# A change to a kernel

A Trainium2 kernel in raw Bass. Each change is traced through the code before it is run; then its result is given, and at the end why.

## The inputs

From the reference program:

~~~python
D_MODEL = 1024
BATCH = 1
SEQ = 256
DEPTH = 2
CHUNK = 64
N_A_LAYERS = DEPTH // 2
N_B_LAYERS = DEPTH - N_A_LAYERS
MIX_WIDTH = D_MODEL
MEM_TOKENS = 256
MEM_HEADS = 4
MEM_WIDTH = D_MODEL // 4
MEM_HEAD_DIM = MEM_WIDTH // MEM_HEADS
A_WIDTH = MIX_WIDTH - MEM_WIDTH
A_HEADS = 4
A_HEAD_DIM = A_WIDTH // A_HEADS
A_CONV = 4
B_HEAD_DIM = 64
B_HEADS = A_WIDTH // B_HEAD_DIM
B_WIDTH = B_HEADS * B_HEAD_DIM
BAND_CHUNKS = 9
BAND = BAND_CHUNKS * CHUNK
KV_PAD = BAND - CHUNK
MAX_REL = 128
REL_SIZE = MAX_REL + CHUNK
D_FF = ((8 * D_MODEL // 3 + 127) // 128) * 128
FFN_CONV = 3
A_IN = 4 * A_WIDTH + 2 * A_HEADS + MEM_WIDTH
B_IN = B_WIDTH + MEM_WIDTH
EPS = 1e-6
D_FF_2 = 2816
N_NORMS = 6
HEAD_DIM = 64
CONV_CH = 512
CONV_K = 31
SWA_HQ = 8
SWA_HKV = 2
SWA_G = SWA_HQ // SWA_HKV
WINDOW = 128
BLK = 128
FOX_H = 16
AB_IN = 2 * CONV_CH + SWA_HQ * HEAD_DIM + 2 * SWA_HKV * HEAD_DIM
AB_OUT = CONV_CH + SWA_HQ * HEAD_DIM
FOX_IN = 3 * FOX_H * HEAD_DIM + FOX_H
NEG = -1e30
def setup_inputs(seed=0):
    out = dict(first_inputs(seed))
    for name, value in second_inputs(seed + 1).items():
        if name != "x":
            out[name + "_2"] = value
    return out
def setup_inputs(seed=0):
    import zlib
    import numpy as np
    out = dict(_drawn_inputs(seed))
    spreads = {}
    factors = {'a_conv_b': 5.126, 'ffn_conv_b': 3.146, 'conv_ln_b_2': 3.628}
    for name, (base, spread) in spreads.items():
        noise = np.random.default_rng([zlib.crc32(name.encode()), seed]).standard_normal(out[name].shape)
        drawn = base * np.exp(spread * noise) if base else spread * noise
        out[name] = __import__('jax').numpy.asarray(drawn.astype(out[name].dtype))
    for name, factor in factors.items():
        out[name] = (out[name] * factor).astype(out[name].dtype)
    return out
~~~

## The kernel

This version passes the check below. Parts that the changes do not touch are left out, as marked.

~~~python
from contextlib import ExitStack
import concourse.bass as bass
from concourse import mybir
F32 = mybir.dt.float32
F32R = mybir.dt.float32r
BF16 = mybir.dt.bfloat16
ALU = mybir.AluOpType
ACT = mybir.ActivationFunctionType
AXX = mybir.AxisListType.X
P = 128
D = 1024
NCH = D // P
SEQ = 256
NTB = SEQ // P
HALF = 512
RING = 10
SLOTE = 1056
EPS = 1e-6
DFF = 2816
FW = 256
STEPS = DFF // FW
LAST = STEPS - 1
FCH = DFF // P
# ... lines 24 to 28 left out
DH = 64
# ... lines 30 to 41 left out
CAUSAL = 3 * P
GATES = 2 * A_HEADS
NARROW = 264
GROUPS = {"M0": (0, 4, 512), "M1": (4, 4, 512), "GQ": (8, 2, NARROW), "VO0": (10, 4, 512), "VO1": (14, 4, 512),
          "QK0": (18, 4, 512), "QK1": (22, 4, 512), "QK2": (26, 4, 512), "VO2": (30, 4, 512),
          "KV0": (108, 4, 512), "KV1": (112, 4, 512), "KV2": (116, 4, 512), "BIN0": (120, 4, 512), "BIN1": (124, 4, 512),
          "ABG": (268, 4, 512), "ABU": (272, 4, 512), "ABQ": (276, 4, 512), "ABK": (280, 2, 256),
          "FVB": (422, 2, NARROW), "FVA": (424, 2, NARROW), "FV0": (426, 4, 512),
          "FP0": (430, 4, 512), "FP1": (434, 4, 512), "FP2": (438, 4, 512), "FP3": (442, 4, 512)}
# ... lines 51 to 64 stand in the diff
OUT = {"a": (34, [6, 7, 0, 1, 2, 3, 4, 5], 2), "band": (128, [0, 1, 2, 3, 4, 5, 6, 7], 4),
       "swa": (282, [4, 5, 6, 7, 0, 1, 2, 3], 4), "fox": (446, [0, 1, 2, 3, 4, 5, 6, 7], 4)}
EVENTS = ["a", 0, "band", 1, 2, "swa", 3, 4, "fox", 5]
EV = {name: n for n, name in enumerate(EVENTS)}
POST = 4
FINAL = EV[1]
FREED = {}
def count_releases():
    n = 0
    for name in ORDER:
        a, ns, _ = GROUPS[name]
        for t in range(a, a + ns - 1):
# ... lines 77 to 93 stand in the diff
PARAM_TILES = 5
C_MIX, C_FFN, C_KV, C_FINAL, C_ACW, C_ACB, C_AHG = 0, 16, 32, 40, 48, 96, 108
C_NG2, C_LNG, C_LNB = 128, 224, 228
C_FCW = [256, 384]
C_FCB = [256 + 66, 384 + 66]
C_CW, C_CB = 512, 636
NORMS = {"a": (1, 1, 0, C_MIX), 0: (2, 2, 1, C_FFN), "kv": (3, 3, 2, C_KV), "band": (3, 4, 2, C_MIX + 8),
# ... lines 101 to 122 left out
def build(nc, x, mem, norm_mix_g, norm_ffn_g, a_w_in, a_gate_b, a_conv_w, a_conv_b, a_head_g, a_w_out,
# ... lines 124 to 128 left out
    with ctx:
        def sb(name, shape, dt=F32):
            return ctx.enter_context(nc.sbuf_tensor(name, shape, dt))
        def sem(name):
            return ctx.enter_context(nc.semaphore(name))
        w_hi = sb("w_hi", [P, RING, SLOTE], F32R)
        with nc.sbuf_tensor("raw", [P, RING, SLOTE], F32) as raw:
            pass
        w_lo = sb("w_lo", [P, RING, SLOTE], F32R)
        x_tok = sb("x_tok", [P, NTB, D])
# ... lines 139 to 146 stand in the diff
        qk = sb("qk", [P, 16, SEQ])
        vals = sb("vals", [P, NTB * D])
        mk = sb("mk", [P, 2, MCH, SEQ])
        mv = sb("mv", [P, 2, NTB, MCH * P])
        p_sb = sb("p_sb", [P, 2, 2 * 512])
        pt_sb = sb("pt_sb", [P, 2, 2 * 512])
        gpad = sb("gpad", [P, 2, 2 + SEQ])
        junk = sb("junk", [P, D], BF16)
        ident = sb("ident", [P, P])
        mean_c = sb("mean_c", [P, P])
        turn8 = sb("turn8", [P, P])
# ... lines 158 to 164 stand in the diff
        gate_b = sb("gate_b", [P, GATES])
        fox_b = sb("fox_b", [P, FOX_H])
        sink = sb("sink", [P, SWA_HQ])
        sink8 = sb("sink8", [P, SWA_HQ])
# ... lines 169 to 179 left out
        rx = sb("rx", [P, NTB])
        ssh = sb("ssh", [P, NTB, 2])
# ... lines 182 to 184 left out
        with nc.sbuf_tensor("aux", [P, B_HEADS * CAUSAL], F32) as aux:
# ... lines 186 to 206 left out
        hg = qk[:, 0:8, :].rearrange("p (b c) t -> p b (c t)", b=NTB)
        qm = qk[:, 14:16, :]
        sqv = tk[:, :, :].rearrange("p b (c t) -> p (b c) t", c=2)
        rstd_c = qk[:, 5, :]
        def diag(j):
            if j < 16:
                return qk[:, 8 + j // 2, j % 2 * P:(j % 2 + 1) * P]
# ... lines 214 to 220 stand in the diff
        hid_t = [p_sb[:, b, FW:2 * FW] for b in range(NTB)]
        gu_t = [p_sb[:, b, 0:2 * FW] for b in range(NTB)]
        gate_cv = [p_sb[:, b, 512:768].rearrange("p (k t) -> p k t", k=2) for b in range(NTB)]
        gate_f = [p_sb[:, b, 768:1024].rearrange("p (k t) -> p k t", k=2) for b in range(NTB)]
        hid_f = [pt_sb[:, b, 0:FW].rearrange("p (k t) -> p k t", k=2) for b in range(NTB)]
# ... lines 226 to 233 stand in the diff
            if kind == "mem0":
                return mem_out[:, part, c - ACH, :]
            return act_parts[:, part, c, :]
        def slot_size(t):
            return 4 * NARROW if t in NARROW_SLOTS else 2 * HALF
# ... lines 239 to 244 stand in the diff
        place, before = {}, {}
        for phase, ways in WAYS.items():
            for n, way in enumerate(ways):
                earlier = [k for k in range(n) if ways[k] == way]
                place[PAIR0[phase] + n] = two[way]
                before[PAIR0[phase] + n] = PAIR0[phase] + earlier[-1] + 1 if earlier else 0
        landed = [sem(f"landed{r}") for r in range(RING)]
        hi_done = sem("hi_done")
        lo_done = sem("lo_done")
        w_tm = sem("w_tm")
        w_dn = sem("w_dn")
        pj_full = [sem(f"pj_full{b}") for b in range(NTB)]
        pj_free = [sem(f"pj_free{b}") for b in range(NTB)]
        t_full = [sem(f"t_full{b}") for b in range(NTB)]
        t_free = [sem(f"t_free{b}") for b in range(NTB)]
        acc_full = sem("acc_full")
# ... lines 261 to 263 left out
        x_upd = sem("x_upd")
        x_fin = sem("x_fin")
        sq_x = sem("sq_x")
        std_x = sem("std_x")
        rx_done = sem("rx_done")
        sq_h = sem("sq_h")
        sum_h = sem("sum_h")
# ... lines 271 to 276 stand in the diff
        ff_cp = [sem(f"ff_cp{b}") for b in range(NTB)]
        ff_cv = [sem(f"ff_cv{b}") for b in range(NTB)]
        ident_ready = sem("ident_ready")
# ... lines 280 to 347 left out
        def cols(c0, c=0, n=1):
            return par[:, c0 + c:c0 + c + n]
        @block.sync
        def _(sp):
            def slot_free(t):
# ... lines 353 to 359 stand in the diff
                a, ns, n = GROUPS[name]
                k, v = NCH // ns, by_rows(w)
                for i in range(ns):
                    slot_free(a + i)
                    sp.dma_start(raw[:, (a + i) % RING, 0:k * n].rearrange("p (k n) -> p k n", k=k),
                                 v[:, i * k:(i + 1) * k, n0:n0 + n]).then_inc(landed[(a + i) % RING], 16)
            def out_rows(phase, w):
                first, order, _ = OUT[phase]
                for i, c in enumerate(order):
                    slot_free(first + i)
# ... lines 370 to 388 stand in the diff
            for b in range(NTB):
                sp.dma_start(x_tok[:, b, :], x[0, b * P:(b + 1) * P, :]).then_inc(x_in[b], 16)
            group("M1", mem_w_kv[1], 0)
# ... lines 392 to 396 left out
            sp.wait_ge(tabr_ready, 1)
            sp.dma_start(tab_dram, tabr).then_inc(tab_out, 16)
            group("VO2", a_w_in[0], 2 * A_WIDTH + 2 * HALF)
            out_rows("a", a_w_out[0])
            def load_relb():
                sp.wait_ge(acc_full, 4 * EV["a"] + 4)
                sp.wait_ge(tab_out, 16)
# ... lines 404 to 417 left out
            out_rows("swa", ab_w_out_2[0])
            def swap_keys():
                for b in range(NTB):
                    sp.wait_ge(t_free[b], TI["ABK"] + 1)
                sp.dma_start(kswap[0:64, :], qk[64:128, 4, :]).then_inc(kswap_in, 16)
                sp.dma_start(kswap[64:128, :], qk[0:64, 4, :]).then_inc(kswap_in, 16)
            ffn(3, ffn_w_gate_2[0, 1], 0, ffn_w_up_2[0, 1], 0, ffn_w_down_2[0, 1], {0: swap_keys})
            ffn(4, ffn_w_gate_2[1, 0], 0, ffn_w_up_2[1, 0], 0, ffn_w_down_2[1, 0])
            for name, n0 in (("FVB", 2824), ("FVA", 2560), ("FV0", 2048)):
                group(name, fox_w_in_2[0], n0)
            fv = by_rows(fox_w_in_2[0])
            for m in range(4):
                for i in range(4):
                    t = GROUPS[f"FP{m}"][0] + i
                    slot_free(t)
                    dst = raw[:, t % RING, 0:2 * HALF].rearrange("p (k n) -> p k n", k=2)
                    for part in range(2):
                        n0 = part * D + m * SEQ
                        sp.dma_start(dst[:, :, part * SEQ:(part + 1) * SEQ], fv[:, 2 * i:2 * i + 2, n0:n0 + SEQ]).then_inc(landed[t % RING], 16)
            out_rows("fox", fox_w_out_2[0])
            ffn(5, ffn_w_gate_2[1, 1], 0, ffn_w_up_2[1, 1], 0, ffn_w_down_2[1, 1])
            for b in range(NTB):
                for half in range(2):
                    sp.wait_ge(x_upd, 4 * EV[5] + 2 * b + half + 1)
                    sp.dma_start(out[0, b * P:(b + 1) * P, half * HALF:(half + 1) * HALF],
                                 x_tok[:, b, half * HALF:(half + 1) * HALF]).then_inc(stored, 16)
# ... lines 444 to 538 left out
        def _(act):
            split = [0]
            def splits(upto):
                while split[0] <= min(upto, SLOTS - 1):
                    t = split[0]
                    act.wait_ge(landed[t % RING], LANDED[t])
                    n = slot_size(t)
                    nc.scalar.copy(w_hi[:, t % RING, 0:n], raw[:, t % RING, 0:n]).then_inc(hi_done, 1)
                    split[0] += 1
            def fetch_table(function):
                nc.scalar.activation(fetch[:, :], eps[:, 0:1], function)
            def moment_x(ni, b):
# ... lines 551 to 554 left out
                else:
                    act.wait_ge(x_upd, 4 * (ni - 1 if ni <= N_FINAL else ni - 2) + 2 * b + 2)
                nc.scalar.activation(junk[:, :], x_tok[:, b, :], ACT.Square, accum_out=ssx[:, b:b + 1]).then_inc(sq_x, 1)
                act.wait_ge(sq_x, 2 * ni + b + 1)
                nc.scalar.activation(ssx[:, b:b + 1], ssx[:, b:b + 1], ACT.Sqrt, bias=eps[:, 0:1], scale=1.0 / D).then_inc(std_x, 1)
            def moment_h(e, b):
# ... lines 561 to 571 stand in the diff
            def normed_hi(key, b):
                idx, inst, ni, col = NORMS[key]
                for half in range(2):
                    act.wait_ge(xt_full, 4 * idx + 2 * b + half + 1)
                    for c in range(4 * half, 4 * half + 4):
                        nc.scalar.activation(act_part(0, c, b), acc[b][half][:, c % 4 * P:(c % 4 + 1) * P], ACT.Copy,
                                             scale=cols(col, c)).then_inc(ah, 1)
            def arrive(e, key, table):
                first = OUT[EVENTS[e]][0] + NCH if EVENTS[e] in OUT else FFN_AT[EVENTS[e]] + 6 * STEPS
# ... lines 581 to 596 left out
            def rx_ready(key, b):
                act.wait_ge(rx_done, 2 * NORMS[key][2] + b + 1)
            def whole(name, b):
# ... lines 600 to 656 stand in the diff
                return nc.scalar.activation(tk[:, b, 0:n], pj[b][:, at:at + n], ACT.Copy, scale=rx[:, b:b + 1])
            def to_values(b, at, lo, n):
                return nc.scalar.activation(vtok[:, b, at:at + n], pj[b][:, lo:lo + n], ACT.Copy, scale=rx[:, b:b + 1])
            def turned(name, dst, b, n):
                act.wait_ge(t_full[b], TI[name] + 1)
                nc.scalar.copy(dst, tb[b][:, 0:n * P].rearrange("p (k t) -> p k t", k=n)).then_inc(t_free[b], 1)
            def exps(phase, n):
# ... lines 664 to 669 left out
                for half in range(2):
                    src = place[g][:, half * 512:] if kind[:3] in ("mem", "ban") else s_sb[:, g % 2, half * 512:]
                    for b, (lo, hi) in enumerate(cuts(kind)):
                        c = 2 * half + b
                        ins = nc.scalar.activation(p_sb[:, g % 2, half * 512 + lo:half * 512 + hi], src[:, lo:hi], ACT.Exp,
                                                   bias=sm[:, c:c + 1], scale=DH ** -0.5, accum_out=sm[:, 4 + c:5 + c])
# ... lines 676 to 953 left out
        def _(dve):
            chain = [0]
            split = [0]
            def step(ins):
                chain[0] += 1
                ins.then_inc(dve_step, 1)
                dve.wait_ge(dve_step, chain[0])
            def splits(upto):
                while split[0] <= min(upto, SLOTS - 1):
                    t = split[0]
                    dve.wait_ge(hi_done, t + 1)
                    r, n = t % RING, slot_size(t)
                    nc.vector.tensor_tensor(w_lo[:, r, 0:n], raw[:, r, 0:n], w_hi[:, r, 0:n], ALU.subtract).then_inc(lo_done, 1)
                    split[0] += 1
            def root_x(ni, b):
                dve.wait_ge(std_x, 2 * ni + b + 1)
                nc.vector.reciprocal(rx[:, b:b + 1], ssx[:, b:b + 1]).then_inc(rx_done, 1)
            def rx_ready(key, b):
                dve.wait_ge(rx_done, 2 * NORMS[key][2] + b + 1)
            def normed_lo(key, b):
                idx, inst, ni, col = NORMS[key]
                for half in range(2):
                    dve.wait_ge(ah, 16 * inst + 8 * b + 4 * half + 4)
                    for c in range(4 * half, 4 * half + 4):
                        nc.vector.scalar_tensor_tensor(out=act_part(1, c, b), in0=acc[b][half][:, c % 4 * P:(c % 4 + 1) * P],
                                                       scalar=cols(col, c), in1=act_part(0, c, b), op0=ALU.mult,
                                                       op1=ALU.subtract).then_inc(al, 1)
            def rows(half):
                return slice(half * HALF, (half + 1) * HALF)
            def residual(e, b):
                p = e - POST
# ... lines 985 to 997 stand in the diff
                    for half in range(2):
                        nc.vector.scalar_tensor_tensor(out=x_tok[:, b, rows(half)], in0=hg[:, b, rows(half)], scalar=rs[:, b:b + 1],
                                                       in1=x_tok[:, b, rows(half)], op0=ALU.mult, op1=ALU.add).then_inc(x_upd, 1)
            def final_norm(b):
                root_x(N_FINAL, b)
                dve.wait_ge(rx_done, 2 * N_FINAL + b + 1)
                dve.wait_ge(x_upd, 4 * FINAL + 2 * b + 2)
                dve.wait_ge(gain_in, 16)
                for half in range(2):
                    nc.vector.scalar_tensor_tensor(out=x_tok[:, b, rows(half)], in0=x_tok[:, b, rows(half)], scalar=rx[:, b:b + 1],
                                                   in1=post_g[:, rows(half)], op0=ALU.mult, op1=ALU.mult).then_inc(x_fin, 1)
            def arrive(e, key):
                first = OUT[EVENTS[e]][0] + NCH if EVENTS[e] in OUT else FFN_AT[EVENTS[e]] + 6 * STEPS
                ni = NORMS[key][2]
                for b in range(NTB):
# ... lines 1013 to 1018 left out
                    if b == 0:
                        splits(first + 3)
                root_x(ni, 1)
# ... lines 1022 to 1086 stand in the diff
                                             tb[b][:, at * P:(at + n) * P].rearrange("p (k t) -> p k t", k=n))
            def scores(phase, n):
                kind, h, _ = PAIRS[phase][n]
                g = PAIR0[phase] + n
# ... lines 1091 to 1459 left out
        def _(pe):
            def mm(dst, a, w, start, stop):
                return nc.tensor.matmul(dst, a, w, start=start, stop=stop, skip_group_check=True)
            def slot_ready(t):
                pe.wait_ge(lo_done, t + 1)
            def whole_slot(t, k):
                n = slot_size(t) // k
                return [w[:, t % RING, 0:k * n].rearrange("p (k n) -> p k n", k=k) for w in (w_hi, w_lo)]
            def project(name, b):
                a, ns, n = GROUPS[name]
                per = NCH // ns
                if GI[name]:
                    pe.wait_ge(pj_free[b], GI[name])
                for k in range(NCH):
                    t = a + k // per
                    if k % per == 0:
                        slot_ready(t)
                    hi, lo = whole_slot(t, per)
                    mm(pj[b][:, 0:n], act_part(0, k, b), hi[:, k % per, :], k == 0, False)
                    mm(pj[b][:, 0:n], act_part(0, k, b), lo[:, k % per, :], False, False)
                    ins = mm(pj[b][:, 0:n], act_part(1, k, b), hi[:, k % per, :], False, k == NCH - 1)
                    if b and k % per == per - 1 and k < NCH - 1:
                        ins.then_inc(w_tm, 1)
                ins.then_inc(pj_full[b], 1)
            def first_project(name, b, key, mid=None):
                a, ns, n = GROUPS[name]
                per, inst = NCH // ns, NORMS[key][1]
                if GI[name]:
                    pe.wait_ge(pj_free[b], GI[name])
                for k in range(NCH):
                    if k % per == 0:
                        slot_ready(a + k // per)
                    hi, lo = whole_slot(a + k // per, per)
                    pe.wait_ge(ah, 16 * inst + 8 * b + k + 1)
                    mm(pj[b][:, 0:n], act_part(0, k, b), hi[:, k % per, :], k == 0, False)
                    mm(pj[b][:, 0:n], act_part(0, k, b), lo[:, k % per, :], False, False)
                if mid:
                    mid()
                for k in range(NCH):
                    hi, lo = whole_slot(a + k // per, per)
                    pe.wait_ge(al, 16 * inst + 8 * b + k + 1)
                    ins = mm(pj[b][:, 0:n], act_part(1, k, b), hi[:, k % per, :], False, k == NCH - 1)
                    if b and k % per == per - 1 and k < NCH - 1:
                        ins.then_inc(w_tm, 1)
                ins.then_inc(pj_full[b], 1)
            def turn(name, b, n, src=None):
                pe.wait_ge(pj_free[b], GI[name] + 1)
                if TI[name]:
                    pe.wait_ge(t_free[b], TI[name])
                src = tk[:, b, :] if src is None else src
                for c in range(n):
                    ins = nc.tensor.transpose(tb[b][:, c * P:(c + 1) * P], src[:, c * P:(c + 1) * P], ident[:, :])
                ins.then_inc(t_full[b], 1)
            def turn_x(key, b):
                idx = NORMS[key][0]
                for half in range(2):
                    if idx == 1:
                        pe.wait_ge(x_in[b], 16)
                    elif idx - 2 == FINAL:
                        pe.wait_ge(x_fin, 2 * b + half + 1)
                    else:
                        pe.wait_ge(x_upd, 4 * (idx - 2) + 2 * b + half + 1)
                    for c in range(4):
                        ins = nc.tensor.transpose(acc[b][half][:, c * P:(c + 1) * P],
# ... lines 1524 to 1539 stand in the diff
                            end = s == LAST and k == 1
                            mm(acc[b][half], h_hi, hi[:, half, :], s == 0 and k == 0, False)
                            mm(acc[b][half], h_hi, lo[:, half, :], False, False)
                            ins = mm(acc[b][half], h_lo, hi[:, half, :], False, end)
                            if end:
                                ins.then_inc(acc_full, 1)
# ... lines 1546 to 1578 stand in the diff
                    c, t = order[i], first + i
                    slot_ready(t)
                    ready(c, b)
                    hi, lo = whole_slot(t, 2)
# ... lines 1583 to 1585 left out
                    for half in range(2):
# ... lines 1587 to 1589 left out
                        if end:
                            ins.then_inc(acc_full, 1)
                    if b and not end:
                        ins.then_inc(w_dn, 1)
# ... lines 1594 to 1969 left out
~~~

## The check

Each version is built for the chip and then run in the instruction-level simulator with its race detector on. The run must end, and the outputs must be finite and agree with the reference within bounds. A version can fail by a data race, a semaphore race, a deadlock, NaN or inf, wrong values, a read of memory that it has not written, or a refusal by the build. The simulator fills memory that was never written with NaN and refuses most reads of bytes that still belong to an earlier tile.

## Change 1, to the kernel above

~~~diff
--- before.py
+++ after.py
@@ -51,14 +51,17 @@
 FFN_AT = [42, 136, 202, 290, 356, 454]
 SLOTS = 520
 for f in range(6):
-    for s in range(STEPS):
-        GROUPS[(f, s)] = (FFN_AT[f] + 6 * s, 4, 512)
-def steps(f):
-    return [(f, s) for s in range(STEPS)]
+    GROUPS[("ffn", f)] = (FFN_AT[f], 4, 512)
+def gate_slots(f, s):
+    return FFN_AT[f] + 4 + 6 * (s - 1)
+def down_slots(f, s):
+    return gate_slots(f, s + 1) + 4 if s < LAST else FFN_AT[f] + 64
+def later(f, s):
+    return LAST * f + s
 NARROW_SLOTS = {a + i for a, ns, n in GROUPS.values() if n == NARROW for i in range(ns)}
-ORDER = ["M0", "M1", "GQ", "VO0", "VO1", "QK0", "QK1", "QK2", "VO2"] + steps(0) + \
-        ["KV0", "KV1", "KV2", "BIN0", "BIN1"] + steps(1) + steps(2) + ["ABG", "ABU", "ABQ", "ABK"] + steps(3) + steps(4) + \
-        ["FVB", "FVA", "FV0", "FP0", "FP1", "FP2", "FP3"] + steps(5)
+ORDER = ["M0", "M1", "GQ", "VO0", "VO1", "QK0", "QK1", "QK2", "VO2"] + [("ffn", 0)] + \
+        ["KV0", "KV1", "KV2", "BIN0", "BIN1"] + [("ffn", 1)] + [("ffn", 2)] + ["ABG", "ABU", "ABQ", "ABK"] + [("ffn", 3)] + [("ffn", 4)] + \
+        ["FVB", "FVA", "FV0", "FP0", "FP1", "FP2", "FP3"] + [("ffn", 5)]
 GI = {name: n for n, name in enumerate(ORDER)}
 TI = {name: n for n, name in enumerate(g for g in ORDER if g not in
                                        ("VO0", "VO1", "VO2", "KV2", "ABG", "FVB", "FVA", "FV0"))}
@@ -77,17 +80,24 @@
             n += 1
             FREED[t] = ("tm", n)
         FREED[a + ns - 1] = ("pj", GI[name] + 1)
+        if name[0] == "ffn":
+            for s in range(1, STEPS):
+                for part in range(2):
+                    t = gate_slots(name[1], s) + 2 * part
+                    n += 1
+                    FREED[t] = ("tm", n)
+                    FREED[t + 1] = ("gu", 2 * later(name[1], s) - 1 + part)
     n = 0
     for e, name in enumerate(EVENTS):
         slots = [OUT[name][0] + i for i in range(NCH)] if name in OUT else \
-            [FFN_AT[name] + 6 * s + 4 + k for s in range(STEPS) for k in range(2)]
+            [down_slots(name, s) + k for s in range(STEPS) for k in range(2)]
         for t in slots[:-1]:
             n += 1
             FREED[t] = ("dn", n)
         FREED[slots[-1]] = ("acc", 4 * e + 4)
 count_releases()
 def split_in_two(t):
-    return any(a <= t < a + 6 * STEPS and (t - a) % 6 < 4 for a in FFN_AT) or 430 <= t < 446
+    return any(a <= t < a + 4 for a in FFN_AT) or 430 <= t < 446
 LANDED = []
 for t in range(SLOTS):
     LANDED.append((LANDED[t - RING] if t >= RING else 0) + (32 if split_in_two(t) else 16))
@@ -139,8 +149,9 @@
         act_parts = sb("act_parts", [P, 2, NCH, SEQ], F32R)
         with nc.sbuf_tensor("tk", [P, NTB, HALF], F32) as tk:
             pass
-        hid_parts = sb("hid_parts", [P, 2, 2, SEQ], F32R)
-        hid_last = sb("hid_last", [P, 2, 2, P], F32R)
+        hid_even = sb("hid_even", [P, 2, 2, SEQ], F32R)
+        hid_odd = sb("hid_odd", [P, 2, 2, SEQ], F32R)
+        rstd = sb("rstd", [P, SEQ])
         with nc.sbuf_tensor("post_g", [P, D], F32) as post_g:
             pass
         mem_out = sb("mem_out", [P, 2, MCH, SEQ], F32R)
@@ -158,7 +169,6 @@
         tri = sb("tri", [P, 2 * P])
         causal = sb("causal", [P, CAUSAL])
         dist = sb("dist", [P, CAUSAL])
-        diag_end = sb("diag_end", [P, P])
         fetch = sb("fetch", [P, 1])
         eps = sb("eps", [P, 2])
         par = sb("par", [P, PARAM_TILES * P])
@@ -214,7 +224,7 @@
             if j < 30:
                 at = (j - 16) // 7 * D + P + (j - 16) % 7 * P
                 return vals[:, at:at + P]
-            return diag_end[:, :]
+            return turn8[:, :]
         vaug = vals[:, 0:NTB * A_HEADS * VA].rearrange("p (b h e) -> p b h e", b=NTB, h=A_HEADS)
         vtok = vals[:, :].rearrange("p (b f) -> p b f", b=NTB)
         gate_t = [p_sb[:, b, 0:FW] for b in range(NTB)]
@@ -226,8 +236,15 @@
         conv_gate = [p_sb[:, b, 0:HALF] for b in range(NTB)]
         def act_part(part, c, b):
             return act_parts[:, part, c, b * P:(b + 1) * P]
+        gate_all = pt_sb[:, 0, 512:1024].rearrange("p (k t) -> p k t", k=2)
+        gate_cv_all = pt_sb[:, 1, 512:1024].rearrange("p (k t) -> p k t", k=2)
+        gate_act = p_sb[:, 0, 0:512].rearrange("p (k t) -> p k t", k=2)
+        hid_all = p_sb[:, 0, 512:1024].rearrange("p (k t) -> p k t", k=2)
+        rstd2 = rstd[:, :].rearrange("p (a t) -> p a t", a=1).to_broadcast([P, 2, SEQ])
+        def hid_whole(s, part):
+            return (hid_odd if s % 2 else hid_even)[:, part, :, :]
         def hid_part(s, b, part):
-            return hid_last[:, part, :, :] if s == LAST and b == 1 else hid_parts[:, part, :, b * P:(b + 1) * P]
+            return hid_whole(s, part)[:, :, b * P:(b + 1) * P]
         def out_whole(kind, c, part):
             if kind == "fox" and c < 4:
                 return fox_parts[:, part, c, :]
@@ -239,6 +256,8 @@
         two = [ctx.enter_context(nc.psum_tensor(f"two{j}", [P, 1024], F32)) for j in range(4)]
         bank = [two[j // 2][:, j % 2 * 512:(j % 2 + 1) * 512] for j in range(8)]
         acc = [[bank[0], bank[1]], [bank[2], bank[3]]]
+        def gate_up(s, part):
+            return bank[(4 if s % 2 else 6) + part]
         pj, tb, st = bank[4:6], bank[6:8], bank[3]
         def hm_turned(b, c):
             return (pj if b else tb)[c // 4][:, c % 4 * P:(c % 4 + 1) * P]
@@ -271,6 +290,15 @@
         std_h = sem("std_h")
         hg_done = sem("hg_done")
         gain_in = sem("gain_in")
+        gu_full = sem("gu_full")
+        rstd_ps = sem("rstd_ps")
+        ff_raw = sem("ff_raw")
+        ff_tap0 = sem("ff_tap0")
+        ff_conv = sem("ff_conv")
+        ff_act = sem("ff_act")
+        ff_hid = sem("ff_hid")
+        ff_hid_hi = sem("ff_hid_hi")
+        ff_hid_lo = sem("ff_hid_lo")
         ff_ga = [sem(f"ff_ga{b}") for b in range(NTB)]
         ff_hi = [sem(f"ff_hi{b}") for b in range(NTB)]
         ff_lo = [sem(f"ff_lo{b}") for b in range(NTB)]
@@ -353,7 +381,7 @@
                 if t < RING:
                     return
                 kind, n = FREED[t - RING]
-                sp.wait_ge({"tm": w_tm, "pj": pj_full[1], "dn": w_dn, "acc": acc_full}[kind], n)
+                sp.wait_ge({"tm": w_tm, "pj": pj_full[1], "gu": gu_full, "dn": w_dn, "acc": acc_full}[kind], n)
             def by_rows(w):
                 return w.rearrange("(k p) n -> p k n", p=P)
             def group(name, w, n0):
@@ -370,19 +398,28 @@
                     sp.dma_start(raw[:, (first + i) % RING, 0:D], w[c * P:(c + 1) * P, :]).then_inc(landed[(first + i) % RING], 16)
             def ffn(f, w_gate, g0, w_up, u0, w_down, between=None):
                 gv, uv = by_rows(w_gate), by_rows(w_up)
-                for s in range(STEPS):
+                for i in range(4):
+                    t = FFN_AT[f] + i
+                    slot_free(t)
+                    dst = raw[:, t % RING, 0:2 * HALF].rearrange("p (k n) -> p k n", k=2)
+                    sp.dma_start(dst[:, :, 0:FW], gv[:, 2 * i:2 * i + 2, g0:g0 + FW]).then_inc(landed[t % RING], 16)
+                    sp.dma_start(dst[:, :, FW:2 * FW], uv[:, 2 * i:2 * i + 2, u0:u0 + FW]).then_inc(landed[t % RING], 16)
+                for s in range(STEPS + 1):
                     if between and s in between:
                         between[s]()
-                    for i in range(4):
-                        t = FFN_AT[f] + 6 * s + i
-                        slot_free(t)
-                        dst = raw[:, t % RING, 0:2 * HALF].rearrange("p (k n) -> p k n", k=2)
-                        sp.dma_start(dst[:, :, 0:FW], gv[:, 2 * i:2 * i + 2, g0 + s * FW:g0 + (s + 1) * FW]).then_inc(landed[t % RING], 16)
-                        sp.dma_start(dst[:, :, FW:2 * FW], uv[:, 2 * i:2 * i + 2, u0 + s * FW:u0 + (s + 1) * FW]).then_inc(landed[t % RING], 16)
-                    for k in range(2):
-                        t = FFN_AT[f] + 6 * s + 4 + k
-                        slot_free(t)
-                        sp.dma_start(raw[:, t % RING, 0:D], w_down[(2 * s + k) * P:(2 * s + k + 1) * P, :]).then_inc(landed[t % RING], 16)
+                    if 1 <= s < STEPS:
+                        for part, (v, n0) in enumerate(((gv, g0), (uv, u0))):
+                            for i in range(2):
+                                t = gate_slots(f, s) + 2 * part + i
+                                slot_free(t)
+                                sp.dma_start(raw[:, t % RING, 0:2 * HALF].rearrange("p (k n) -> p k n", k=4),
+                                             v[:, 4 * i:4 * i + 4, n0 + s * FW:n0 + (s + 1) * FW]).then_inc(landed[t % RING], 16)
+                    if s:
+                        for k in range(2):
+                            t = down_slots(f, s - 1) + k
+                            slot_free(t)
+                            c = 2 * (s - 1) + k
+                            sp.dma_start(raw[:, t % RING, 0:D], w_down[c * P:(c + 1) * P, :]).then_inc(landed[t % RING], 16)
             for b in range(NTB):
                 sp.dma_start(mem_tok[:, b, :], mem[0, b * P:(b + 1) * P, :]).then_inc(mem_in[b], 16)
             group("M0", mem_w_kv[0], 0)
@@ -561,11 +598,12 @@
                 p, scale = e - POST, (1.0 if EVENTS[e] in OUT else 4.0) / D
                 bias = eps[:, 0:1] if EVENTS[e] in OUT else eps[:, 1:2]
                 act.wait_ge(acc_full, 4 * e + 2 * b + 1)
-                nc.scalar.activation(junk[:, 0:HALF], acc[b][0], ACT.Square, accum_out=ssh[:, b, 0:1]).then_inc(sq_h, 1)
+                gain = 1.0 if EVENTS[e] in OUT else rx[:, b:b + 1]
+                nc.scalar.activation(junk[:, 0:HALF], acc[b][0], ACT.Square, scale=gain, accum_out=ssh[:, b, 0:1]).then_inc(sq_h, 1)
                 act.wait_ge(sq_h, 4 * p + 2 * b + 1)
                 nc.scalar.activation(msh[:, b:b + 1], ssh[:, b, 0:1], ACT.Identity, bias=bias, scale=scale).then_inc(sum_h, 1)
                 act.wait_ge(acc_full, 4 * e + 2 * b + 2)
-                nc.scalar.activation(junk[:, HALF:D], acc[b][1], ACT.Square, accum_out=ssh[:, b, 1:2]).then_inc(sq_h, 1)
+                nc.scalar.activation(junk[:, HALF:D], acc[b][1], ACT.Square, scale=gain, accum_out=ssh[:, b, 1:2]).then_inc(sq_h, 1)
                 act.wait_ge(sq_h, 4 * p + 2 * b + 2)
                 act.wait_ge(sum_h, 2 * p + b + 1)
                 nc.scalar.activation(msh[:, b:b + 1], ssh[:, b, 1:2], ACT.Sqrt, bias=msh[:, b:b + 1], scale=scale).then_inc(std_h, 1)
@@ -600,57 +638,55 @@
                 act.wait_ge(pj_full[b], GI[name] + 1)
             def ffn(f, conv):
                 first = FFN_AT[f]
-                def silu(s, b):
-                    whole((f, s), b)
-                    if s == 0:
-                        rx_ready(f, b)
+                def silu(b):
+                    whole(("ffn", f), b)
+                    rx_ready(f, b)
                     nc.scalar.activation(gate_t[b], pj[b][:, 0:FW], ACT.Silu, scale=rx[:, b:b + 1]).then_inc(ff_ga[b], 1)
-                def hid_hi(s, b):
-                    act.wait_ge(t_full[b], TI[(f, s)] + 1)
-                    nc.scalar.copy(hid_part(s, b, 0), tb[b][:, 0:2 * P].rearrange("p (k t) -> p k t", k=2)).then_inc(ff_hi[b], 1)
-                def take(s, b):
-                    whole((f, s), b)
-                    if s == 0:
-                        rx_ready(f, b)
-                    nc.scalar.activation(gu_t[b], pj[b], ACT.Copy, scale=rx[:, b:b + 1]).then_inc(pj_free[b], 1)
-                def conv_hid(s, b):
-                    n = STEPS * f + s
-                    act.wait_ge(t_full[b], TI[(f, s)] + 1)
-                    if n:
-                        act.wait_ge(ff_cv[1], n)
+                def hid_hi(b):
+                    act.wait_ge(t_full[b], TI[("ffn", f)] + 1)
+                    nc.scalar.copy(hid_part(0, b, 0), tb[b][:, 0:2 * P].rearrange("p (k t) -> p k t", k=2)).then_inc(ff_hi[b], 1)
+                def take(b):
+                    whole(("ffn", f), b)
+                    rx_ready(f, b)
+                    nc.scalar.activation(gu_t[b][:, 0:FW], pj[b][:, 0:FW], ACT.Copy, scale=rx[:, b:b + 1])
+                    nc.scalar.copy(gu_t[b][:, FW:2 * FW], pj[b][:, FW:2 * FW]).then_inc(pj_free[b], 1)
+                def conv_hid(b):
+                    act.wait_ge(t_full[b], TI[("ffn", f)] + 1)
+                    if f:
+                        act.wait_ge(ff_cv[1], f)
                     nc.scalar.copy(gpad[:, :, 2 + b * P:2 + (b + 1) * P],
                                    tb[b][:, 0:2 * P].rearrange("p (k t) -> p k t", k=2)).then_inc(ff_cp[b], 1)
-                    act.wait_ge(ff_cv[b], n + 1)
+                    act.wait_ge(ff_cv[b], f + 1)
                     nc.scalar.activation(gate_f[b], gate_cv[b], ACT.Silu).then_inc(ff_ga[b], 1)
-                    act.wait_ge(t_free[b], TI[(f, s)] + 1)
-                    nc.scalar.copy(hid_part(s, b, 0), hid_f[b]).then_inc(ff_hi[b], 1)
+                    act.wait_ge(t_free[b], TI[("ffn", f)] + 1)
+                    nc.scalar.copy(hid_part(0, b, 0), hid_f[b]).then_inc(ff_hi[b], 1)
                 go, out_of = (take, conv_hid) if conv else (silu, hid_hi)
-                go(0, 0)
+                go(0)
                 splits(first + 7)
-                go(0, 1)
+                go(1)
                 splits(first + 9)
-                out_of(0, 0)
-                go(1, 0)
-                out_of(0, 1)
-                out_of(1, 0)
-                splits(first + 13)
-                go(1, 1)
-                out_of(1, 1)
-                splits(first + 19)
-                for s in range(2, LAST):
-                    go(s, 0)
-                    splits(first + 6 * s + 7)
-                    out_of(s, 0)
-                    splits(first + 6 * s + 9)
-                    go(s, 1)
-                    splits(first + 6 * s + 11)
-                    out_of(s, 1)
-                    splits(first + 6 * s + 13)
-                go(LAST, 0)
-                splits(first + 6 * LAST + 7)
-                out_of(LAST, 0)
-                go(LAST, 1)
-                out_of(LAST, 1)
+                out_of(0)
+                out_of(1)
+                for s in range(1, STEPS):
+                    n = later(f, s)
+                    act.wait_ge(ff_raw, n)
+                    if conv:
+                        if n > 1:
+                            act.wait_ge(ff_act, n - 1)
+                        for k in range(2):
+                            c = 2 * s + k
+                            ins = nc.scalar.activation(gate_cv_all[:, k, :], gate_all[:, k, :], ACT.Identity,
+                                                       bias=cols(C_FCB[f], c), scale=cols(C_FCW[f] + 2 * FCH, c))
+                        ins.then_inc(ff_tap0, 1)
+                        splits(gate_slots(f, s) + 7)
+                        act.wait_ge(ff_conv, n)
+                    if n > 1:
+                        act.wait_ge(ff_hid, n - 1)
+                    nc.scalar.activation(gate_act, gate_cv_all if conv else gate_all, ACT.Silu).then_inc(ff_act, 1)
+                    splits(gate_slots(f, s) + 9)
+                    act.wait_ge(ff_hid, n)
+                    nc.scalar.copy(hid_whole(s, 0), hid_all).then_inc(ff_hid_hi, 1)
+                    splits(gate_slots(f, s) + 11)
             def to_tk(name, key, b, n=HALF, at=0):
                 whole(name, b)
                 rx_ready(key, b)
@@ -985,13 +1021,17 @@
                 if e < POST:
                     for half in range(2):
                         dve.wait_ge(acc_full, 4 * e + 2 * b + half + 1)
-                        nc.vector.tensor_tensor(x_tok[:, b, rows(half)], acc[b][half], x_tok[:, b, rows(half)], ALU.add).then_inc(x_upd, 1)
+                        nc.vector.scalar_tensor_tensor(out=x_tok[:, b, rows(half)], in0=acc[b][half],
+                                                       scalar=1.0 if EVENTS[e] in OUT else rx[:, b:b + 1],
+                                                       in1=x_tok[:, b, rows(half)], op0=ALU.mult, op1=ALU.add).then_inc(x_upd, 1)
                 else:
                     if b == 0:
                         dve.wait_ge(gain_in, 16 * (p + 2))
                     for half in range(2):
                         dve.wait_ge(sq_h, 4 * p + 2 * b + half + 1)
-                        nc.vector.tensor_tensor(hg[:, b, rows(half)], acc[b][half], post_g[:, rows(half)], ALU.mult).then_inc(hg_done, 1)
+                        nc.vector.scalar_tensor_tensor(out=hg[:, b, rows(half)], in0=acc[b][half],
+                                                       scalar=1.0 if EVENTS[e] in OUT else rx[:, b:b + 1],
+                                                       in1=post_g[:, rows(half)], op0=ALU.mult, op1=ALU.mult).then_inc(hg_done, 1)
                     dve.wait_ge(std_h, 2 * p + b + 1)
                     step(nc.vector.reciprocal(rs[:, b:b + 1], msh[:, b:b + 1]))
                     dve.wait_ge(hg_done, 4 * p + 2 * b + 2)
@@ -1022,65 +1062,68 @@
                 splits(first + 5)
             def ffn(f, conv):
                 first = FFN_AT[f]
-                def gated(s, b):
-                    if s == 0:
-                        rx_ready(f, b)
-                    dve.wait_ge(ff_ga[b], STEPS * f + s + 1)
-                    nc.vector.scalar_tensor_tensor(out=hid_t[b], in0=pj[b][:, FW:2 * FW], scalar=rx[:, b:b + 1], in1=gate_t[b],
-                                                   op0=ALU.mult, op1=ALU.mult).then_inc(pj_free[b], 1)
-                def hid_lo(s, b):
-                    dve.wait_ge(ff_hi[b], STEPS * f + s + 1)
-                    nc.vector.tensor_tensor(hid_part(s, b, 1), tb[b][:, 0:2 * P].rearrange("p (k t) -> p k t", k=2), hid_part(s, b, 0),
+                def gated(b):
+                    dve.wait_ge(ff_ga[b], f + 1)
+                    nc.vector.tensor_tensor(hid_t[b], pj[b][:, FW:2 * FW], gate_t[b], ALU.mult).then_inc(pj_free[b], 1)
+                def hid_lo(b):
+                    dve.wait_ge(ff_hi[b], f + 1)
+                    nc.vector.tensor_tensor(hid_part(0, b, 1), tb[b][:, 0:2 * P].rearrange("p (k t) -> p k t", k=2), hid_part(0, b, 0),
                                             ALU.subtract).then_inc(t_free[b], 1)
-                def conv_hid(s, b):
-                    n = STEPS * f + s
-                    dve.wait_ge(ff_cp[b], n + 1)
+                def conv_hid(b):
+                    dve.wait_ge(ff_cp[b], f + 1)
                     for k in range(2):
-                        c = 2 * s + k
                         ins = nc.vector.tensor_scalar(gate_cv[b][:, k, :], gpad[:, k, 2 + b * P:2 + (b + 1) * P],
-                                                      cols(C_FCW[f] + 2 * FCH, c), cols(C_FCB[f], c), ALU.mult, ALU.add)
+                                                      cols(C_FCW[f] + 2 * FCH, k), cols(C_FCB[f], k), ALU.mult, ALU.add)
                     for j in (1, 0):
                         step(ins)
                         for k in range(2):
                             ins = nc.vector.scalar_tensor_tensor(out=gate_cv[b][:, k, :], in0=gpad[:, k, j + b * P:j + (b + 1) * P],
-                                                                 scalar=cols(C_FCW[f] + j * FCH, 2 * s + k), in1=gate_cv[b][:, k, :],
+                                                                 scalar=cols(C_FCW[f] + j * FCH, k), in1=gate_cv[b][:, k, :],
                                                                  op0=ALU.mult, op1=ALU.add)
                     ins.then_inc(ff_cv[b], 1)
-                    dve.wait_ge(ff_ga[b], n + 1)
+                    dve.wait_ge(ff_ga[b], f + 1)
                     nc.vector.tensor_tensor(hid_f[b], gate_f[b], tb[b][:, 2 * P:4 * P].rearrange("p (k t) -> p k t", k=2),
                                             ALU.mult).then_inc(t_free[b], 1)
-                    dve.wait_ge(ff_hi[b], n + 1)
-                    nc.vector.tensor_tensor(hid_part(s, b, 1), hid_f[b], hid_part(s, b, 0), ALU.subtract).then_inc(ff_lo[b], 1)
-                def go(s, b):
-                    if not conv:
-                        gated(s, b)
+                    dve.wait_ge(ff_hi[b], f + 1)
+                    nc.vector.tensor_tensor(hid_part(0, b, 1), hid_f[b], hid_part(0, b, 0), ALU.subtract).then_inc(ff_lo[b], 1)
                 out_of = conv_hid if conv else hid_lo
-                go(0, 0)
+                if not conv:
+                    gated(0)
                 splits(first + 7)
-                go(0, 1)
+                if not conv:
+                    gated(1)
                 splits(first + 9)
-                out_of(0, 0)
-                go(1, 0)
-                out_of(0, 1)
-                out_of(1, 0)
-                splits(first + 13)
-                go(1, 1)
-                out_of(1, 1)
-                splits(first + 19)
-                for s in range(2, LAST):
-                    go(s, 0)
-                    splits(first + 6 * s + 7)
-                    out_of(s, 0)
-                    splits(first + 6 * s + 9)
-                    go(s, 1)
-                    splits(first + 6 * s + 11)
-                    out_of(s, 1)
-                    splits(first + 6 * s + 13)
-                go(LAST, 0)
-                splits(first + 6 * LAST + 7)
-                out_of(LAST, 0)
-                go(LAST, 1)
-                out_of(LAST, 1)
+                dve.wait_ge(rstd_ps, f + 1)
+                step(nc.vector.tensor_copy(rstd[:, :], acc[0][0][:, 0:SEQ]))
+                out_of(0)
+                out_of(1)
+                for s in range(1, STEPS):
+                    n = later(f, s)
+                    dve.wait_ge(gu_full, 2 * n - 1)
+                    if n > 1:
+                        dve.wait_ge(ff_act, n - 1)
+                    nc.vector.tensor_tensor(gate_all, gate_up(s, 0).rearrange("p (k t) -> p k t", k=2), rstd2, ALU.mult).then_inc(ff_raw, 1)
+                    if conv:
+                        splits(gate_slots(f, s) + 7)
+                        dve.wait_ge(ff_tap0, 10 * f + s)
+                        for back in (1, 2):
+                            for k in range(2):
+                                ins = nc.vector.scalar_tensor_tensor(
+                                    out=gate_cv_all[:, k, back:SEQ], in0=gate_all[:, k, 0:SEQ - back],
+                                    scalar=cols(C_FCW[f] + (2 - back) * FCH, 2 * s + k), in1=gate_cv_all[:, k, back:SEQ],
+                                    op0=ALU.mult, op1=ALU.add)
+                            if back == 1:
+                                step(ins)
+                        ins.then_inc(ff_conv, 1)
+                    splits(gate_slots(f, s) + 9)
+                    dve.wait_ge(gu_full, 2 * n)
+                    dve.wait_ge(ff_act, n)
+                    if n > 1:
+                        dve.wait_ge(ff_hid_lo, n - 1)
+                    nc.vector.tensor_tensor(hid_all, gate_act, gate_up(s, 1).rearrange("p (k t) -> p k t", k=2), ALU.mult).then_inc(ff_hid, 1)
+                    dve.wait_ge(ff_hid_hi, n)
+                    nc.vector.tensor_tensor(hid_whole(s, 1), hid_all, hid_whole(s, 0), ALU.subtract).then_inc(ff_hid_lo, 1)
+                    splits(gate_slots(f, s) + 11)
             def turned(name, dst, b, at, n):
                 dve.wait_ge(t_full[b], TI[name] + 1)
                 return nc.vector.tensor_copy(dst[:, :, b * P:(b + 1) * P],
@@ -1524,16 +1567,44 @@
                                                   x_tok[:, b, (4 * half + c) * P:(4 * half + c + 1) * P], ident[:, :])
                     ins.then_inc(xt_full, 1)
             def ffn(f, conv):
-                def turn_hid(s, b):
-                    turn((f, s), b, 4 if conv else 2, gu_t[b] if conv else hid_t[b])
-                def down(s, b, halves):
-                    if conv:
-                        pe.wait_ge(ff_lo[b], STEPS * f + s + 1)
+                def turn_hid(b):
+                    turn(("ffn", f), b, 4 if conv else 2, gu_t[b] if conv else hid_t[b])
+                def spread_rstd():
+                    for b in range(NTB):
+                        pe.wait_ge(rx_done, 2 * NORMS[f][2] + b + 1)
+                        ins = nc.tensor.matmul(acc[0][0][:, b * P:(b + 1) * P], rx[:, b:b + 1].to_broadcast([P, P]), ident[:, :],
+                                               start=True, stop=True, skip_group_check=True)
+                    ins.then_inc(rstd_ps, 1)
+                def gate_or_up(s, part):
+                    n, dst = later(f, s), gate_up(s, part)
+                    if s >= 3:
+                        pe.wait_ge(ff_hid if part else ff_raw, n - 2)
+                    elif s == 2:
+                        pe.wait_ge(t_free[part], TI[("ffn", f)] + 1)
                     else:
-                        pe.wait_ge(t_free[b], TI[(f, s)] + 1)
-                    for half in halves:
+                        pe.wait_ge(pj_free[part], GI[("ffn", f)] + 1)
+                    for i in range(2):
+                        t = gate_slots(f, s) + 2 * part + i
+                        slot_ready(t)
+                        hi, lo = whole_slot(t, 4)
+                        for k in range(4):
+                            for m in range(2):
+                                c, d = 4 * i + k, dst[:, m * SEQ:(m + 1) * SEQ]
+                                w = slice(m * P, (m + 1) * P)
+                                mm(d, hi[:, k, w], act_parts[:, 0, c, :], c == 0 and m == 0, False)
+                                mm(d, hi[:, k, w], act_parts[:, 1, c, :], False, False)
+                                ins = mm(d, lo[:, k, w], act_parts[:, 0, c, :], False, c == NCH - 1)
+                        ins.then_inc(gu_full if i else w_tm, 1)
+                def down(s, b):
+                    if s:
+                        pe.wait_ge(ff_hid_lo, later(f, s))
+                    elif conv:
+                        pe.wait_ge(ff_lo[b], f + 1)
+                    else:
+                        pe.wait_ge(t_free[b], TI[("ffn", f)] + 1)
+                    for half in range(2):
                         for k in range(2):
-                            t = FFN_AT[f] + 6 * s + 4 + k
+                            t = down_slots(f, s) + k
                             slot_ready(t)
                             hi, lo = whole_slot(t, 2)
                             h_hi, h_lo = hid_part(s, b, 0)[:, k, :], hid_part(s, b, 1)[:, k, :]
@@ -1546,33 +1617,22 @@
                             elif b and half:
                                 ins.then_inc(w_dn, 1)
                 turn_x(f, 0)
-                first_project((f, 0), 0, f, lambda: turn_x(f, 1))
-                first_project((f, 0), 1, f)
-                turn_hid(0, 0)
-                project((f, 1), 0)
-                turn_hid(0, 1)
-                down(0, 0, (0, 1))
-                turn_hid(1, 0)
-                project((f, 1), 1)
-                down(0, 1, (0, 1))
-                down(1, 0, (0, 1))
-                turn_hid(1, 1)
-                for s in range(2, LAST):
-                    project((f, s), 0)
-                    down(s - 1, 1, (0, 1))
-                    turn_hid(s, 0)
-                    project((f, s), 1)
-                    down(s, 0, (0, 1))
-                    turn_hid(s, 1)
-                project((f, LAST), 0)
-                down(LAST - 1, 1, (0,))
-                turn_hid(LAST, 0)
-                project((f, LAST), 1)
-                down(LAST, 0, (0,))
-                turn_hid(LAST, 1)
-                down(LAST, 0, (1,))
-                down(LAST - 1, 1, (1,))
-                down(LAST, 1, (0, 1))
+                first_project(("ffn", f), 0, f, lambda: turn_x(f, 1))
+                first_project(("ffn", f), 1, f)
+                spread_rstd()
+                turn_hid(0)
+                gate_or_up(1, 0)
+                turn_hid(1)
+                gate_or_up(1, 1)
+                for s in range(1, LAST):
+                    down(s - 1, 0)
+                    down(s - 1, 1)
+                    gate_or_up(s + 1, 0)
+                    gate_or_up(s + 1, 1)
+                down(LAST - 1, 0)
+                down(LAST, 0)
+                down(LAST - 1, 1)
+                down(LAST, 1)
             def project_out(phase, ready, between=None):
                 first, order, early = OUT[phase]
                 def chunk(i, b):
~~~

### Trace

1. Inventory, in diff order.
- Tables: one group `("ffn", f)` of 4 slots per FFN; `gate_slots`, `down_slots`, `later`; shorter `ORDER`, so `GI` and `TI` are renumbered.
- - `count_releases`: new `"tm"`/`"gu"` entries; of an FFN's slots, `split_in_two` keeps 32 increments only for the first 4.
- SBUF: `hid_even`, `hid_odd`, `rstd` replace `hid_parts`, `hid_last`; `diag_end` gives way to `turn8`. Views `gate_all`, `gate_cv_all`, `gate_act`, `hid_all` lie on `pt_sb` and `p_sb`.
- PSUM: `gate_up` uses banks 4,5 for odd s and 6,7 for even s. Nine semaphores are added.
- SP: `slot_free` gains `"gu"`; `ffn` is reordered, with `between` inside the later loop.
- ACT: `moment_h` scales by `rx`; `ffn` is rewritten. DVE: `residual` scales by `rx`; `ffn` is rewritten.
- PE: `spread_rstd`, `gate_or_up`, and a new `down` order.

2. Do the slot numbers tile? With AT as base: first group 0-3; gate/up s=1 is 4-7; down 0 is 8,9; gate/up 2 is 10-13; down 1 is 14,15; gate/up 10 is 58-61; down 9 is 62,63; down 10 is 64,65. That makes 66 slots, and 454+66=520=`SLOTS`. SP's issue order is the same sequence.

3. Release counts. `first_project` at b=1 gives 3 `w_tm`. Then `ins.then_inc(gu_full if i else w_tm, 1)` gives tm, gu per part. After s the gu counts are 2n-1 and 2n, with n=10f+s. `("gu", 2 * later(...) - 1 + part)` gives the same. Down slots keep s order on `w_dn`, and the final tail at b=1 runs LAST-1 and then LAST. They agree.

4. Bank reuse. s=1 waits `pj_free[part]`; s=2 waits `t_free[part]`; s>=3 waits `ff_raw`/`ff_hid` at n-2, which are the reads of the same bank. At s=10 that is n-2 = the s=8 read. The next phase's projection follows `down(LAST, ...)`, which waited `ff_hid_lo`, so banks 4-7 have been read. Ordered.

5. Accumulation in one bank by two column halves. Only `c == 0 and m == 0` starts; m=1 finds its bits clear and overwrites. The Trainium skill's PSUM page gives exactly this idiom: start on the first matmul in the bank, disjoint columns. Shapes are lhsT [128,128], rhs [128,256], out 256 of 512 columns. `whole_slot(t, 4)` gives n=256, matching the DMA layout. Right.

6. `spread_rstd`: the sum over k of rx[k]·ident[k,n] is rx[n] on every row. It writes bank 0 after `al` for b=0 was awaited, so `normed_lo` has read it. The DVE copy precedes `out_of(0)`, whose `t_free[0]` or `ff_lo[0]` gates `down(0, 0)`. The copy goes through `step`, so the later `rstd2` reads are fenced. Each half is written before the copy.

7. Values: the gate is multiplied by rstd before conv or SiLU; up is left raw, and the output row is multiplied by `rx`. Since rx is per token, it commutes through down. The s=0 paths `take` and `gated` likewise leave up raw. Conv taps: weight 2 at t, 1 at t-1, 0 at t-2, with the missing left columns meaning zero. Is `rx` replaced too soon? `root_x` waits `std_x`, which follows `moment_x`, which waits for `x_upd`. Values hold.

8. `hid_even`/`hid_odd` reuse: `hid_whole(s, 0)` is written after `ff_hid` n, which needs `gu_full` 2n, and PE issues gate/up s after `down(s-2)`. For s=2 that is down 0; for s=10, down 8. `tk` shares 1024 floats per partition with `hid_even`, as it did with `hid_parts`. `gate_act` covers `hid_t[0]`, but ACT has passed `t_full[0]`. Closed.

9. Splits against ring, s=2 (gs=10): +7 reaches 17, which needs slot 7 freed; +9 reaches 19, which needs down-0 slot 9; +11 reaches 21, which needs slot 11, by `gu_full` of s=2 part 0. All precede the waits that use them. No cycle here.

10. The moved `between` call. Before, `between[0]()` ran ahead of the four first slots. Now the `for i in range(4)` loop with `slot_free(t)` comes first, and `between[0]` follows. Who uses key 0? `ffn(3, ..., {0: swap_keys})`. Does any of the slots 290-293 wait for something that needs `kswap`?
- 290 waits FREED[280], ABK's first slot: `w_tm`, fine.
- 291 waits FREED[281]: `pj_full[1]` of ABK, fine.
- 292 waits FREED[282]. 282 is `OUT["swa"][0]`, so the entry is `("dn", n)`: `w_dn` from `project_out("swa")` at b=1, chunk order[0]=4.
- 293 waits FREED[283], chunk 5.

11. Does swa chunk 4 need the swapped keys? `AB_OUT = CONV_CH + SWA_HQ * HEAD_DIM`: rows 0-511 read as conv, 512-1023 as attention, so chunks 4-7 are attention. `SWA_G` is 4, so heads 0 and 1 form chunk 4 and share kv head 0. That head's keys sit in one 64-partition half of `qk[:, 4, :]`; a head in the other half takes them from `kswap`, filled only by the two DMAs in `swap_keys`. Chunk 5 has heads 2 and 3, the same case. The lines waiting for `kswap_in` and the PE order of swa are left out, but `ready(c, b)` stands before each chunk's matmuls and `w_dn` comes only on b=1.

12. Could conv be in chunks 4-7 instead? The layer norm `C_LNG` spans four conv chunks and finishes late, while `OUT` puts 4-7 early. That fits attention first. So SP stops at `slot_free(292)` for `w_dn`; `w_dn` needs attention chunk 4, which needs `kswap`; and the `kswap` DMAs stand behind SP's wait. Previously SP waited only for `t_free` at `TI["ABK"] + 1` before loading `kswap`. The cycle does not depend on timing.

13. Remaining places. `load_relb` waits on event "a", which lies behind it in slot order; its key is left out. `turn8` as the 31st diagonal overwrites a constant whose other users are left out, so nothing rests on it. SBUF grows by 1024-512+256-128=640 floats, 2560 bytes per partition; the total cannot be formed.

14. Weighing: FFN arithmetic, banks and counts trace clean. The fault first met is the cycle at slot 292, certain if attention chunk 4 uses `kswap`, as the printed widths indicate. The forecast is a hang in the swa phase, with SP waiting on `w_dn` and the attention side waiting on `kswap_in`.

Verdict before the run: it deadlocks (chance of passing: 9 in 100).

### Result

The version deadlocked.

~~~text
DeadlockException: Deadlock detected!
simulate(): machine quiescent with 44 timeline(s) still parked — deadlock:
  core 0 I-1317: parked on SemWait { wait: SyncWait { sync_type: semaphore, id: 171, ant_name: Some("h_max"), wait_mode: sem_ge_imm, wait_value: Some(11), wait_reg: None }, receive_overhead_ns: 35 }
  core 0 I-13377: parked on SemWait { wait: SyncWait { sync_type: semaphore, id: 208, ant_name: Some("kswap_in"), wait_mode: sem_ge_imm, wait_value: Some(32), wait_reg: None }, receive_overhead_ns: 29 }
[cut]
~~~

## Trying a fix

Steps 10 to 12 found it: `between[0]` now follows `slot_free(292)`. One parked wait is `kswap_in` at 32, the sum of the two 16-count DMAs in `swap_keys`; neither can be issued. The other printed wait, `h_max` at 11, is likely downstream; the list is cut.

~~~diff
--- before.py
+++ after.py
@@ -399,4 +399,6 @@
             def ffn(f, w_gate, g0, w_up, u0, w_down, between=None):
                 gv, uv = by_rows(w_gate), by_rows(w_up)
+                if between and 0 in between:
+                    between[0]()
                 for i in range(4):
                     t = FFN_AT[f] + i
@@ -406,5 +408,5 @@
                     sp.dma_start(dst[:, :, FW:2 * FW], uv[:, 2 * i:2 * i + 2, u0:u0 + FW]).then_inc(landed[t % RING], 16)
                 for s in range(STEPS + 1):
-                    if between and s in between:
+                    if s and between and s in between:
                         between[s]()
                     if 1 <= s < STEPS:
~~~

`swap_keys` again runs before slots 290 to 293 and waits only for `t_free` at `TI["ABK"] + 1`, which no later slot gates. It runs once, so `kswap_in` reaches 32 and no count or space total moves. Nonzero keys stay where the change put them. The remaining risk is a fault that the hang hid: `turn8` now serves as the last diagonal, and its other readers are left out. A pass is the likelier outcome. Chance of passing: 77 in 100.

The patched version passed the check.

The pass confirms that the early `between[0]()` cures the cycle: both `kswap` copies are issued before SP reaches `slot_free(292)`. It adds no wait and gives up nothing of the change, since only the first callback goes back to its old place. Any other call of `ffn` with key 0 also has its callback back ahead of its first four slots, though the calls in left-out lines cannot be checked. The patched version was not run on a chip.

## Why change 1 failed

The rule that decides the case comes from the code: a queue issues in order, and a semaphore wait sits on the issuing sequencer, as the Trainium skill's DMA page also says. A DMA that stands behind a wait cannot help to satisfy it.

Before the change, `between[0]` ran ahead of the first `slot_free` of its FFN, which kept the copies clear of every ring wait there. A chip would hang as well (not run there).

The trace in hindsight. The forecast was right. Step 10 decided it: slot 292 minus `RING` is 282, and `FREED[282]` is the first `dn` entry of "swa". Steps 11 and 12 inferred from `AB_OUT` and the chunk order that attention is behind chunks 4 and 5, as the lines that wait for `kswap_in` were left out. The message shows such a wait, and the pass bears the inference out. SP's own wait for `w_dn` is not in the printed part of the message; it follows from `FREED[282]`.

The patched version settles two open points of step 13 for the check: `turn8` as the last diagonal and the SBUF total stand there unchanged. The third, `load_relb`, runs without a deadlock, whatever its key. The FFN banks, counts and splits of steps 2 to 9 are kept as well.

To carry over. When a load loop with ring-slot waits is moved ahead of a callback on the same issuing queue, take each moved slot, find the release that it waits for, and check whether that release needs data which the callback itself loads.
